# A change to a kernel

A Trainium2 kernel in raw Bass. Each change is traced through the code before it is run; then its result is given, and at the end why.

## The inputs

From the reference program:

~~~python
D_MODEL = 1024
BATCH = 1
SEQ = 512
DEPTH = 2
GLA_HEADS = 4
GLA_DK = D_MODEL // 2 // GLA_HEADS
GLA_DV = D_MODEL // GLA_HEADS
GLA_GATE_RANK = 16
GLA_TAU = 16.0
GLA_CHUNK = 64
SWA_HEADS = 16
SWA_KV_HEADS = 2
SWA_HD = 64
WINDOW = 128
SWA_BLOCK = 128
N_BUCKETS = 32
MAX_DISTANCE = 128
PEER_HEADS = 8
PEER_NKEYS = 128
PEER_NEXPERTS = PEER_NKEYS * PEER_NKEYS
PEER_QDIM = 256
PEER_TOPK = 16
PEER_TOKEN_BLOCK = 128
EPS = 1e-6
GLA_QK_W = GLA_HEADS * GLA_DK
GLA_V_W = GLA_HEADS * GLA_DV
SWA_Q_W = SWA_HEADS * SWA_HD
SWA_KV_W = SWA_KV_HEADS * SWA_HD
SPLIT_SIZES = (GLA_QK_W, GLA_QK_W, GLA_V_W, GLA_GATE_RANK, GLA_V_W, SWA_Q_W, SWA_KV_W, SWA_KV_W, D_MODEL, D_MODEL)
IN_W = GLA_QK_W * 2 + GLA_V_W * 2 + GLA_GATE_RANK + SWA_Q_W + SWA_KV_W * 2 + D_MODEL * 2
kernel_name = 'hybrid_gla_swa_peer_block'
_drawn_inputs = setup_inputs
def setup_inputs(seed: int = 0) -> dict:
    key = jax.random.key(seed)
    ks = jax.random.split(key, 21)
    f32 = jnp.float32
    nrm = lambda k, shape, s: jax.random.normal(k, shape, f32) * s
    L, D = DEPTH, D_MODEL
    return {
        'x': nrm(ks[0], (BATCH, SEQ, D), 1.0),
        'c': nrm(ks[1], (BATCH, D), 1.0),
        'w_ada': nrm(ks[2], (L, D, 6 * D), 0.5 * D ** -0.5),
        'b_ada': nrm(ks[3], (L, 6 * D), 0.02),
        'norm1_g': 1.0 + nrm(ks[4], (L, D), 0.02),
        'w_in': nrm(ks[5], (L, D, IN_W), D ** -0.5),
        'gla_gate_w2': nrm(ks[6], (L, GLA_GATE_RANK, GLA_QK_W), GLA_GATE_RANK ** -0.5),
        'gla_gate_b': nrm(ks[7], (L, GLA_QK_W), 0.1),
        'gla_norm_g': 1.0 + nrm(ks[8], (L, GLA_DV), 0.02),
        'swa_qnorm_g': 1.0 + nrm(ks[9], (L, SWA_HD), 0.02),
        'swa_knorm_g': 1.0 + nrm(ks[10], (L, SWA_HD), 0.02),
        'swa_sinks': nrm(ks[11], (L, SWA_HEADS), 0.5),
        'rel_bias': nrm(ks[12], (N_BUCKETS, SWA_HEADS), 0.2),
        'w_up_a': nrm(ks[13], (L, GLA_V_W, D), GLA_V_W ** -0.5),
        'w_up_b': nrm(ks[14], (L, SWA_Q_W, D), SWA_Q_W ** -0.5),
        'w_out': nrm(ks[15], (L, D, D), D ** -0.5),
        'norm2_g': 1.0 + nrm(ks[16], (L, D), 0.02),
        'peer_wq': nrm(ks[17], (L, D, PEER_HEADS * PEER_QDIM), D ** -0.5),
        'peer_subkeys': nrm(ks[18], (L, 2, PEER_NKEYS, PEER_QDIM // 2), (PEER_QDIM // 2) ** -0.5),
        'peer_u': nrm(ks[19], (L, PEER_NEXPERTS, D), D ** -0.5),
        'peer_v': nrm(ks[20], (L, PEER_NEXPERTS, D), 1.0),
    }
def setup_inputs(seed=0):
    import zlib
    import numpy as np
    out = dict(_drawn_inputs(seed))
    spreads = {}
    factors = {'gla_norm_g': 3.495, 'swa_qnorm_g': 7.51, 'swa_knorm_g': 6.515, 'swa_sinks': 53.692}
    for name, (base, spread) in spreads.items():
        noise = np.random.default_rng([zlib.crc32(name.encode()), seed]).standard_normal(out[name].shape)
        drawn = base * np.exp(spread * noise) if base else spread * noise
        out[name] = __import__('jax').numpy.asarray(drawn.astype(out[name].dtype))
    for name, factor in factors.items():
        out[name] = (out[name] * factor).astype(out[name].dtype)
    return out
~~~

## The kernel

This version passes the check below. Parts that the changes do not touch are left out, as marked.

~~~python
from contextlib import ExitStack
import numpy as np
import concourse.bass as bass
from concourse import mybir
ALU = mybir.AluOpType
ACT = mybir.ActivationFunctionType
F32 = mybir.dt.float32
F32R = mybir.dt.float32r
U32 = mybir.dt.uint32
AX_X = mybir.AxisListType.X
P = 128
DEPTH, SEQ, D = 2, 512, 1024
TT = SEQ // P
KC = D // P
GH, DK, DV, CHUNK = 4, 128, 256, 64
SH, HD = 16, 64
EPS = 1e-6
NEG = -1.0e30
LOWEST = -3.0e38
GLA_TAU = 16.0
PH, NK, TOPK = 8, 128, 16
PICKS = PH * TOPK
DT = TT - 1
DSEQ = DT * P
VB = 6
RING = 8
SPLITS = 4
ROW0 = 9
FIRST_PAIRS = 6
EARLY_BANDS = 10
BAND_BANKS = (0, 1, 4, 5, 6, 7)
ROOTS = (8, 9, 0, 1, 2, 3, 4, 5, 6, 7)
ROOT_BANKS = (4, 5, 6, 7, 2, 3, 6, 7, 2, 3)
LOW0 = 12
# ... lines 35 to 41 stand in the diff
U_VE = U_U + NK
N_SPLIT = U_VE + NK
N_ADA1 = 2 * KC
N_ADA2 = N_ADA - N_ADA1
RAW = 4
FILL = [None if _i % 4 == 0 else U_MIXA + 3 + _i - _i // 4 for _i in range(SH)]
PER_ITEM = 12 * 3 * KC // SH
SWAPPED = {U_OUT - 3: U_OUT - 2, U_OUT - 2: U_OUT - 3}
def held(m):
    return SWAPPED[m] if m in SWAPPED else m
def streamed_at(m):
    return N_ADA2 * (m - 2) // (U_SQ - 2), N_ADA2 * (m - 1) // (U_SQ - 2)
ORDER_OF = []
for _l in range(DEPTH):
    _o = [("w", 0), ("w", 1)]
    for _m in range(2, U_SQ):
        _o += [("a", N_ADA1 + n) for n in range(*streamed_at(_m))] + [("w", _m)]
    _o += [("w", m) for m in range(U_SQ, U_MIXB + 2)]
    for _m in range(U_MIXB + 2, U_OUT + 2, 2):
        _o += [("w", held(_m)), ("w", held(_m + 1))]
        if _l < DEPTH - 1:
# ... lines 63 to 72 left out
COLUMN_UNITS = ([(m, "act") for m in range(U_Q, U_V)] + [(m, "act") for m in range(U_SQ, U_MIXA)]
                + [(m, "act" if held(m) % 2 == 0 else "dve") for m in range(U_MIXA, U_OUT)]
                + [(m, "dve") for m in range(U_WQ, U_U)] + [(m, "act") for m in range(U_U, U_VE)])
ORDER = {m: n for n, (m, _) in enumerate(COLUMN_UNITS)}
DONE = {}
# ... lines 78 to 84 left out
def constants():
# ... lines 86 to 89 left out
    c[:, C_SCAN:C_SCAN + SEQ] = (np.arange(SEQ) % CHUNK != 0)[None, :]
    same = i[:, None] // CHUNK == i[None, :] // CHUNK
    c[:, C_CAUSAL:C_CAUSAL + P] = same & (i[:, None] <= i[None, :])
# ... lines 93 to 112 left out
def clears_by(l, p):
    first, last = PLACE[l]["w", U_SQ] - START[l], PLACE[l]["w", U_U - 8] - START[l]
    return CLEARS * min(max(p - first + 1, 0), last - first) // (last - first)
def put_after(n):
    return PUT_FIRST + n * PUT_UNITS // (DT * PICKS)
# ... lines 118 to 121 left out
class Chain:
# ... lines 123 to 131 left out
    def leave(self, count):
        assert self.n == self.per, self.n
        self.off, self.n = 0, self.saved + count * self.per
def trunk(nc, stream, x_in, c_in, cols_in, rows_in, w2_in, sub_in, rel_in, onehot_in, mask_in, const_in,
          out):
    band_d = nc.dram_tensor("band_bias", (SH, P * 384), F32, kind="Internal").ap()
    act_d = nc.dram_tensor("expert_act", (NK * P * SEQ, 1), F32, kind="Internal").ap()
    act_units = act_d.rearrange("(i j t) o -> i j (t o)", i=NK, j=P)
# ... lines 140 to 144 left out
    def at(name, kb, shape, dt=F32):
        return nc.alloc_sbuf_tensor_at(name, shape, dt, offset=base + int(kb * 1024))
# ... lines 147 to 150 left out
    h_hi = at("h_hi", 48, [P, KC, SEQ], F32R)
    h_lo = at("h_lo", 64, [P, KC, SEQ], F32R)
# ... lines 153 to 163 left out
    qT_s = at("qT_s", Z + 32, [P, 8, SEQ])
    kT_s = at("kT_s", Z + 48, [P, 2, SEQ])
    vT_s = at("vT_s", Z + 52, [P, SEQ])
    v_s = at("v_s", Z + 54, [P, TT, P])
    q_g = at("q_g", Z + 56, [P, GH, SEQ])
    k_g = at("k_g", Z + 64, [P, GH, SEQ])
    kinv = at("kinv", Z + 72, [P, GH, SEQ])
    ktail = at("ktail", Z + 80, [P, GH, TT, P])
    tmp = at("tmp", Z + 88, [P, 5, SEQ])
    attnT = at("attnT", Z + 98, [P, 2, GH, P])
    soft_odd = at("soft_odd", Z + 98, [P, SEQ])
    state = at("state", Z + 102, [P, 2, GH, DV])
    state_2 = at("state_2", 88.5, [P, GH, DV])
    w2 = at("w2", Z + 102, [16, SEQ])
    lrT = at("lrT", Z + 110, [16, SEQ])
# ... lines 179 to 181 left out
    inv_rms = at("inv_rms", Z + 110, [P, SEQ])
    spread = at("spread", Z + 104, [P, 3, P])
    squares = [at(f"square{b}", Z + kb, [P, SEQ]) for b, kb in enumerate((64, 66, 68, 70, 96, 110))]
    hf = at("hf", Z + 88, [P, 4, SEQ])
    oa_hi = at("oa_hi", Z + 56, [P, KC, SEQ], F32R)
    oa_lo = at("oa_lo", Z + 72, [P, KC, SEQ], F32R)
# ... lines 188 to 191 left out
    ob_hi = at("ob_hi", Z + 0, [P, KC, SEQ], F32R)
    ob_lo = at("ob_lo", Z + 32, [P, KC, SEQ], F32R)
    mixedT = at("mixedT", Z + 96, [P, KC, SEQ])
    sig_a = at("sig_a", 84.5, [P, 2, SEQ])
    sig = at("sig", Z + 72, [P, 4, SEQ])
    part = at("part", Z + 80, [P, 2, SEQ])
    diag = at("diag", Z + 48, [P, 16, P])
    xadd = at("xadd", Z + 56, [P, TT, SEQ])
    scores = at("scores", Z + 0, [P, TT, 16, P])
    gel = at("gel", Z + 32, [P, 2, SEQ])
    q_hi = at("q_hi", Z + 36, [P, 2, SEQ], F32R)
    q_lo = at("q_lo", Z + 40, [P, 2, SEQ], F32R)
# ... lines 204 to 206 left out
    top = at("top", Z + 48, [P, TT, 16, TOPK])
    topf = at("topf", Z + 56, [P, TT, 16, TOPK])
    rest = at("rest", Z + 60, [P, TT, 256])
    cand = at("cand", Z + 64, [P, TT, 256])
    best = at("best", Z + 68, [P, TT, PH, TOPK])
    posi = at("posi", Z + 70, [P, TT, PH, TOPK], U32)
# ... lines 213 to 216 left out
    match = at("match", Z + 76, [P, PH * TOPK, TOPK])
    pair_s = at("pair_s", Z + 84, [P, TT, 2, P])
    pair_t = at("pair_t", Z + 88, [P, TT, 2, TOPK])
    pair_i = at("pair_i", Z + 88.5, [P, TT, 2, TOPK], U32)
    pair_r = at("pair_r", Z + 89, [P, TT, 2, P])
    e_id = at("e_id", Z + 75, [P, TT, 32])
    shift = at("shift", Z + 75.5, [P, DT, 32])
# ... lines 224 to 230 left out
    gate_r = at("gate_r", Z + 26, [P, DT, PH, TOPK])
    gate_v = at("gate_v", Z + 28, [P, DT, PH, TOPK])
    gate_i = at("gate_i", Z + 29.5, [P, DT, PH, TOPK], U32)
    same = at("same", Z + 84, [P, DT * TOPK * (PICKS - TOPK)])
    gate_f = at("gate_f", Z + 106, [P, DT, PH, TOPK])
# ... lines 236 to 240 left out
    ysum = at("ysum", Z + 26, [P, DT, 512])
    g_lo = at("g_lo", Z + 36, [P, 2, 8, DSEQ], F32R)
    a_in = at("a_in", Z + 60, [P, 4, 2, DSEQ])
# ... lines 244 to 254 left out
    with ExitStack() as ctx:
# ... lines 256 to 288 left out
        gexp_in, gexp, picked_ready = sem("gexp_in"), sem("gexp"), sem("picked_ready")
        zeros_made, zeros_stored, gate_cleared = sem("zeros_made"), sem("zeros_stored"), sem("gate_cleared")
        gate_put = [sem(f"gate_put{tt}") for tt in range(DT)]
        gel_stored = [sem("gel_stored0"), sem("gel_stored1")]
        ag_loaded, w_prod, w_hi_ready, w_ready = ([sem(f"ag_loaded{b}") for b in range(4)], sem("w_prod"),
# ... lines 294 to 298 left out
        acts_got = [sem(f"acts_got{g}") for g in range(PH)]
# ... lines 300 to 331 left out
        def _(sp):
            def load(place, b):
                sp.dma_start(raw[:, b, :], stream[bass.ds(place, 1)].rearrange("o p f -> p (o f)")
                             ).then_inc(raw_loaded[b], 16)
            def load_split(l, m, b):
                sp.wait_ge(lo_ready, m + (l * U_VE - RAW + 1))
                load(m + (PLACE[l]["w", 0 + U_U] - U_U + N_ADA1), b)
# ... lines 339 to 352 left out
            def clear_gates(l, n):
                rows = gate_d[l].rearrange("(n p r f) o -> n p r (f o)", n=CLEARS, p=P, f=512)
                sp.dma_start(rows[n], zero_d.unsqueeze(1).to_broadcast([P, NK * P * DSEQ // (CLEARS * P * 512), 512])
# ... lines 356 to 393 left out
            for l in range(DEPTH):
# ... lines 395 to 414 left out
                    sp.wait_ge(band_stored, 64)
                def load_bias(h):
                    sp.dma_start(bias_s[:, h % 4, :], band_d[h, P - 1:P - 1 + P * 383].rearrange(
                        "(q s) -> q s", s=383)[:, 0:256]).then_inc(bias_loaded[h % 4], 16)
                sp.wait_ge(bias_free, l * 13 + 1)
                if l < DEPTH - 1:
                    sp.dma_start(silu_row[:], c_in).then_inc(c_loaded, 16)
                for h in range(4):
                    load_bias(h)
                load_listed(l, swa, swa + RAW)
                at_item = swa + RAW
                for g in range(SH // 2 - 2):
                    count = sum(FILL[i] is not None for i in (2 * g, 2 * g + 1))
                    load_listed(l, at_item, at_item + count)
                    at_item += count
                    sp.wait_ge(bias_free, l * 13 + 2 * g + 3)
                    load_bias(2 * g + 4)
                    load_bias(2 * g + 5)
                queries = PLACE[l]["w", U_WQ + RAW] - START[l]
                load_listed(l, at_item, queries)
# ... lines 435 to 448 stand in the diff
                    load_pair(pair, b)
# ... lines 450 to 459 stand in the diff
                    load_down(l, n)
                for b in range(4):
                    reload_pair(4 + b, b)
                for n in range(RAW, RING):
                    load_down(l, n)
                for s in range(2):
                    sp.wait_ge(gel_stored[s], 16 + (l + 1) * (NK // 2) * 16)
                for t in range(-2, NK):
                    if t + RING + 2 < NK:
                        load_down(l, t + RING + 2)
                    for j in pairs_lowered_at(t):
                        if j + 4 < NK // 2:
                            reload_pair(j + 4, j % 4)
            for tt in range(TT):
                sp.wait_ge(out_ready, tt + 1)
                sp.dma_start(out[tt * P:(tt + 1) * P, :], x[:, tt, :]).then_inc(out_stored, 16)
            sp.wait_ge(out_stored, 16 * TT)
        @block.scalar
        def _(act):
            step = Chain(act, act_step)
# ... lines 480 to 498 left out
            def column_out(l, m, dst, func=ACT.Copy):
                act.activation(dst, ps[0:dst.shape[0], ORDER[m] % 2, :], func).then_inc(col_act, 1)
# ... lines 501 to 545 left out
            def first_squares(k):
                for n, tt in enumerate((1, 2, 3, 0) if k % 2 == 0 else range(TT)):
                    if k % 2 == 0 and tt == 0:
                        act.wait_ge(x_ready, (k - 1) * TT + 1)
                    else:
                        act.wait_ge(x_half, (k - 1) // 2 * (TT + DT) + (tt + 1 if k % 2 else TT + DT))
# ... lines 552 to 612 left out
            def transposed_hi(dst, count):
                for c in range(KC):
                    act.wait_ge(tr_mm, count // 2 + c + 1)
                    copy(dst[:, c, :], ps[:, 4 + c % 4, :]).then_inc(tr_hi, 1)
            act.sem_inc(gel_stored[0], 16)
            act.sem_inc(gel_stored[1], 16)
# ... lines 619 to 627 left out
            for l in range(DEPTH):
# ... lines 629 to 642 left out
                def decays(h):
# ... lines 644 to 647 left out
                    act.activation(small[:, 40 + h * 8:48 + h * 8], tmp[:, 1, CHUNK - 1:SEQ:CHUNK], ACT.Exp,
# ... lines 649 to 740 left out
                for m in range(U_WQ, U_U):
# ... lines 742 to 750 left out
                def split_up(i, n, u):
                    act.wait_ge(raw_loaded[u % RAW], (i * (n // RAW) + ((SLOT[l]["w", U_U] + u) // RAW + 1)) * 16)
                    copy(up_hi(u), raw[:, u % RAW, :]).then_inc(hi_ready, 1)
                def experts(i, n, first, extra=None, opens=False):
                    for b in range(4):
                        u = first + b
                        act.wait_ge(unit_used, used(l, i * n + (U_U + u)))
                        act.wait_ge(gel_stored[b % 2], i * (n * 8) + 16 * (l * NK + u - b % 2) // 2 + 16)
                        act.activation(gel[:, b % 2, :], ps[:, b % 2, :], ACT.Gelu_apprx_tanh).then_inc(col_act, 1)
                        if opens and b == 0:
                            split_up(i, n, 2)
                            split_up(i, n, 3)
                        if u < LAST4 - 2:
                            split_up(i, n, u + 4)
                        elif LAST4 <= u < NK - 2:
                            split_up(i, n, u + 2)
                        elif u >= NK - 2:
                            split_down(l, u + 2 - NK)
                        if extra:
                            extra(b)
                        act.wait_ge(col_act, i * n + (l * ACT_DONE + DONE[U_U][1] + u))
                        act.dma_start(act_units[bass.ds(i * n + u, 1)].rearrange("o j t -> j (o t)"),
                                      gel[:, b % 2, :]).then_inc(gel_stored[b % 2], 16)
                def gate_exp(e0):
                    def extra(b):
                        if e0 + b in EXP_AT:
                            g = EXP_AT.index(e0 + b)
                            act.wait_ge(gexp_in, l * 4 + g + 1)
                            picks = best[:, :, 2 * g:2 * g + 2, :]
# ... lines 780 to 788 stand in the diff
                    act.wait_ge(w_prod, l * 64 + j + 1)
                    copy(g_hi[:, j // 4 % 2, j % 4 * 2:j % 4 * 2 + 2, :], a_in[:, j % 4]).then_inc(w_hi_ready, 1)
                experts(0, 4, 124, pair_hi)
                split_down(l, 2)
                split_down(l, 3)
                for n in range(NK - 1):
                    act.wait_ge(unit_used, used(l, U_VE + n))
                    if n + SPLITS < NK:
                        split_down(l, n + SPLITS)
                    elif l < DEPTH - 1 and n < NK - 2:
                        split_early(l + 1, n + SPLITS - NK)
                    if l < DEPTH - 1 and n == NK - 3:
                        load_sqrt()
                    for j in pairs_lowered_at(n + 2):
                        pair_hi(j)
                if l < DEPTH - 1:
                    first_squares(2 * l + 2)
                    second_squares(2 * l + 2, 0, TT)
        @block.gpsimd
        def _(pool):
            def split_up(l, i, n, u):
                pool.wait_ge(hi_ready, i * n + (l * N_SPLIT + U_U + u + 1))
# ... lines 811 to 816 left out
            def fetch_act(k):
                pool.indirect_dma_start(out=acts0[:, k:k + 1], out_offset=None, in_=act_d,
                                        in_offset=bass.IndirectOffsetOnAxis(ap=e_act[:, k:k + 1], axis=0)
                                        ).then_inc(acts_got[k // TOPK], 16)
            def put_gate(l, n):
                h, tt, c = n // (DT * TOPK), n // TOPK % DT, n % TOPK
                if tt == 0 and c == 0:
                    pool.wait_ge(picked_ready, l * PH + h + 1)
                if c == 0 and h:
                    pool.wait_ge(gate_put[tt], 16 * (l * PICKS + h * TOPK))
                pool.indirect_dma_start(out=gate_d[l],
                                        out_offset=bass.IndirectOffsetOnAxis(ap=gate_i[:, tt, h, c:c + 1], axis=0),
                                        in_=gate_v[:, tt, h, c:c + 1], in_offset=None
                                        ).then_inc(gate_put[tt], 16)
            def fetch_row(l, k):
                if k >= VB:
                    pool.wait_ge(row_added, l * PICKS + k - VB + 1)
                pool.indirect_dma_start(out=down[k % VB][:], out_offset=None, in_=down_d[l],
                                        in_offset=bass.IndirectOffsetOnAxis(ap=e_row[:, k:k + 1], axis=0)
                                        ).then_inc(down_got[k % VB], 16)
            for l in range(DEPTH):
                for m in range(U_U):
# ... lines 839 to 843 left out
                with pool.Fori(0, LOW0 // RAW) as i:
# ... lines 845 to 847 left out
                for n in range(DT * PICKS):
                    if put_after(n) > put_after(n - 1):
                        pool.wait_ge(unit_used, used(l, U_U + put_after(n)))
                    put_gate(l, n)
                pool.wait_ge(down_stored, (l + 1) * NK * 16)
                for s in range(2):
                    pool.wait_ge(gel_stored[s], 16 + (l + 1) * (NK // 2) * 16)
                for k in range(TOPK):
                    fetch_act(k)
                for k in range(PICKS):
                    fetch_row(l, k)
                    if k + TOPK < PICKS:
                        fetch_act(k + TOPK)
        @block.tensor
        def _(pe):
            def column_unit(bank, sta_hi, sta_lo, mov_hi, mov_lo, width=P, arriving=None, before=0):
                o = ps[0:width, bank, :]
                for c in range(KC):
                    if arriving:
                        pe.wait_ge(arriving, before + c + 1)
                    w = slice(c * P, c * P + width)
# ... lines 869 to 890 left out
            def column(l, m, mov_hi, mov_lo, width=P, arriving=None, before=0):
                pe.wait_ge(lo_ready, l * U_VE + m + 1)
                n = ORDER[m]
                if n >= 2:
                    eng, count = DONE[COLUMN_UNITS[n - 2][0]]
                    if eng == "act":
                        pe.wait_ge(col_act, l * ACT_DONE + count)
                    else:
                        pe.wait_ge(col_dve, l * DVE_DONE + count)
                column_unit(n % 2, w_hi[:, m % 2, :], w_lo[:, m % 2, :], mov_hi, mov_lo, width, arriving, before)
            def unit(l, m):
                if m in ORDER:
# ... lines 903 to 913 left out
                    column(l, m, *mov, width=16 if m == U_LR else P, **ready)
# ... lines 915 to 930 left out
            def first_units():
                def band(h, o):
                    g = 32 * (h % 4)
                    pe.matmul(o, rel[g:g + 32, h:h + 1].to_broadcast([32, P]), onehot[g:g + 32], start=True, stop=False)
# ... lines 935 to 962 left out
            def transposed(src, count):
                for c in range(KC):
                    if c >= 4:
                        pe.wait_ge(tr_done, count + c - 3)
                    for tt in range(TT):
                        mm = pe.transpose(ps[:, 4 + c % 4, tt * P:(tt + 1) * P], src[:, tt, c * P:(c + 1) * P], ident)
# ... lines 969 to 972 left out
            for l in range(DEPTH):
# ... lines 974 to 1010 left out
                for p in range(TT):
# ... lines 1012 to 1024 left out
                    between = U_SQ + 3 * p if p else U_SQ + 1
                    unit(l, between)
                    updates(l, p, 1)
                    for m in range(between + 1, min(U_SQ + 3 * p + 3, U_MIXA)):
# ... lines 1029 to 1102 left out
                def fill(i):
                    for n in range(i * PER_ITEM, (i + 1) * PER_ITEM):
# ... lines 1105 to 1108 left out
                        if n % (3 * KC) == 0:
                            pe.wait_ge(lo_ready, l * U_VE + m + 1)
                            eng, count = DONE[COLUMN_UNITS[ORDER[m] - 2][0]]
                            if eng == "act":
                                pe.wait_ge(col_act, l * ACT_DONE + count)
                            else:
                                pe.wait_ge(col_dve, l * DVE_DONE + count)
# ... lines 1116 to 1177 left out
                def experts(i, n, first, extra=None):
                    for b in range(4):
                        e = i * n + (first + b)
                        pe.wait_ge(lo_ready, e + (l * U_VE + U_U + 1))
                        pe.wait_ge(col_act, e + (l * ACT_DONE + DONE[U_U][1] - 2))
# ... lines 1183 to 1186 left out
                with pe.Fori(1, LAST4 // 4) as i:
                    experts(i, 4, 0)
                experts(0, 4, LAST4)
                def sum_group(g, s, opens=False, closes=False):
                    for u in range(8):
# ... lines 1192 to 1194 left out
                        row_unit(u % 4, 2 + u // 4 * DT, down_hi(u), down_low(u), g_hi[:, s], g_lo[:, s], DT, opens, closes,
# ... lines 1196 to 1198 left out
                with pe.Fori(1, 7) as i:
# ... lines 1200 to 1204 left out
        def _(dve):
# ... lines 1206 to 1210 left out
            def norm(k):
                scale0, shift0 = (8, 0) if k % 2 == 0 else (32, 24)
                dve.wait_ge(half_sq, k * TT)
                step(dve.tensor_scalar(small[:, 80:84], small[:, 80:84], 1.0 / D, EPS, ALU.mult, ALU.add))
                dve.wait_ge(sumsq, (k + 1) * TT)
                step(dve.scalar_tensor_tensor(out=small[:, 4:8], in0=small[:, 0:4], scalar=1.0 / D, in1=small[:, 80:84],
                                              op0=ALU.mult, op1=ALU.add))
# ... lines 1218 to 1221 left out
                for c in range(0, KC + 2, 2):
                    if c < KC:
# ... lines 1224 to 1226 left out
                        dve.tensor_scalar(hf[:, c % 4, :], ps[:, 4 + c % 4, :], mod[:, scale0 + c:scale0 + c + 1],
                                          mod[:, shift0 + c:shift0 + c + 1], ALU.mult, ALU.add).then_inc(hf_ready, 1)
# ... lines 1229 to 1236 left out
            def first_norm():
# ... lines 1238 to 1241 left out
                step(dve.tensor_scalar(small[:, 4:8], small[:, 0:4], 1.0 / D, EPS, ALU.mult, ALU.add))
# ... lines 1243 to 1263 left out
            def transposed_lo(dst, hi, count):
                for c in range(KC):
                    dve.wait_ge(tr_hi, count + c + 1)
# ... lines 1267 to 1269 left out
            def modulation_unit(w, row, n):
                dve.tensor_tensor_reduce(w, w, row[:], 1.0, 0.0, ALU.mult, ALU.add, accum_out=mod[:, n:n + 1]
# ... lines 1272 to 1281 left out
            def finish_pair(c):
                dve.wait_ge(ada_used, 2 * c + 2)
                step(tt_op(mod[:, c:c + 9:8], mod[:, c:c + 9:8], cols[:, 0, V_BADA + c:V_BADA + c + 9:8], ALU.add))
                dve.scalar_tensor_tensor(out=mod[:, 8 + c:9 + c], in0=mod[:, 8 + c:9 + c], scalar=1.0,
                                         in1=cols[:, 0, V_N1 + c:V_N1 + c + 1], op0=ALU.add, op1=ALU.mult
                                         ).then_inc(mod_ready, 1)
            def modulation(l, first, count, ready):
                dve.wait_ge(ada_used, ready)
                w = slice(first, first + count)
                step(tt_op(mod[:, w], mod[:, w], cols[:, l, V_BADA + first:V_BADA + first + count], ALU.add))
                a, v = (8, V_N1) if first == 0 else (32, V_N2)
                step(dve.scalar_tensor_tensor(out=mod[:, a:a + 8], in0=mod[:, a:a + 8], scalar=1.0,
                                              in1=cols[:, l, v:v + 8], op0=ALU.add, op1=ALU.mult))
            def decay_of(l, h):
                k = l * GH + h
                dve.wait_ge(soft, k + 1)
                step(dve.tensor_scalar(tmp[:, 1, :], ps[:, 2 + h % 2, :], cols[:, l, V_GB + h:V_GB + h + 1], 0.0,
                                       ALU.add, ALU.min))
                step(tt_op(tmp[:, 2, :], tmp[:, 1, :], soft_of(h), ALU.subtract))
                step(dve.tensor_tensor_scan(tmp[:, 1, :], const[:, C_SCAN:C_SCAN + SEQ], tmp[:, 2, :], 0.0,
                                            ALU.mult, ALU.add))
                last = tmp[:, 1, CHUNK - 1:SEQ:CHUNK].unsqueeze(2).to_broadcast([P, SEQ // CHUNK, CHUNK])
# ... lines 1304 to 1318 left out
            for l in range(DEPTH):
# ... lines 1320 to 1334 left out
                step(tt_op(r16, r16, rows[:, 0:DV].unsqueeze(1).to_broadcast([P, 16, DV]), ALU.mult))
                step(dve.memset(attnT[:], 0.0))
                dve.wait_ge(band_stored, 64)
                mask = const[:, C_CAUSAL:C_CAUSAL + P].bitcast(U32).unsqueeze(1).to_broadcast([P, GH, P])
                def update(p, half):
# ... lines 1340 to 1342 left out
                    for e in range(2 if p < TT - 1 else 1):
                        c = 2 * p + e
                        for h in (2 * half, 2 * half + 1):
# ... lines 1346 to 1348 left out
                            else:
                                ins = dve.scalar_tensor_tensor(out=state_at(c + 1, h), in0=state_at(c, h),
                                                               scalar=small[:, 40 + h * 8 + c:41 + h * 8 + c], in1=u,
                                                               op0=ALU.mult, op1=ALU.add)
# ... lines 1353 to 1356 left out
                for p in range(TT):
# ... lines 1358 to 1365 left out
                    if p == TT - 1:
                        dve.wait_ge(sq_mm, (l + 1) * 10)
                        step(dve.tensor_scalar(inv_rms[:], ps[:, 7, :], EPS, None, ALU.add))
# ... lines 1369 to 1372 left out
                    step(dve.tensor_scalar(small[:, 76:80], small[:, 72:76], 1.0 / DV, EPS, ALU.mult, ALU.add))
# ... lines 1374 to 1382 left out
                for g in range(4):
                    r = slice(32 * g, 32 * g + 32)
                    ins = dve.tensor_copy(spread[r].rearrange("k r (a b) -> k (r a) b", b=HD),
                                          ident[r, 32 * g:32 * g + 6].unsqueeze(2).to_broadcast([32, 6, HD]))
# ... lines 1387 to 1391 left out
                def rooted(first, last):
                    for n in range(first, last):
                        t = ROOTS[n]
                        src = qT_s[:, t, :] if t < 8 else kT_s[:, t - 8, :]
                        g = cols[:, l, V_QN:V_QN + 1] if t < 8 else cols[:, l, V_KN:V_KN + 1]
                        dve.wait_ge(root_mm, l * 10 + n + 1)
                        dve.scalar_tensor_tensor(out=src, in0=src, scalar=g, in1=ps[:, ROOT_BANKS[n], :], op0=ALU.mult,
# ... lines 1399 to 1404 left out
                def normalise(i):
# ... lines 1406 to 1408 left out
                    step(tt_op(den, den, small[:, w + 8:w + 12], ALU.add))
# ... lines 1410 to 1414 left out
                for i in range(SH):
# ... lines 1416 to 1421 left out
                    if half == 0:
# ... lines 1423 to 1425 left out
                        tt_op(lg[:, :, 0, P:2 * P], lp[:, :, 0, P:2 * P], bias[:, :, P:2 * P], ALU.add)
                        step(tt_op(lg[:, :, 1, :], lp[:, :, 1, :], bias, ALU.add))
                    else:
                        step(tt_op(lg, lp, bias.unsqueeze(2).to_broadcast([P, 2, 2, 256]), ALU.add))
# ... lines 1430 to 1432 left out
                    step(dve.tensor_reduce(small[:, w:w + 4], logits_of(i), AX_X, ALU.max))
# ... lines 1434 to 1460 left out
                for c in range(KC):
# ... lines 1462 to 1472 left out
                    tt_op(mixedT[:, c, :], mixedT[:, c, :], part[:, c % 2, :], ALU.add).then_inc(mixed_sum, 1)
# ... lines 1474 to 1482 left out
                for m in range(U_OUT, U_WQ):
                    if (m - U_OUT) % 4 == 3:
                        dh = (m - U_OUT) // 4
                        w = slice(dh * 512, dh * 512 + 512)
                        for tt in range(TT):
                            if tt < TT - 1:
                                dve.wait_ge(tile_done, l * (2 * TT - 2 + DT - 1) + dh * (TT - 1) + tt + 1)
                            else:
                                dve.wait_ge(unit_used, used(l, m))
                            mult = tt_op(xadd[:, tt, :], ps[:, 4 + tt, :], grow[:, 0, w], ALU.mult)
                            if dh == 0:
                                mult.then_inc(row_dve, 1)
                                dve.wait_ge(row_dve, l * TT + tt + 1)
                                tt_op(x[:, tt, w], x[:, tt, w], xadd[:, tt, :], ALU.add).then_inc(x_half, 1)
                            else:
                                step(mult)
                                tt_op(x[:, tt, w], x[:, tt, w], xadd[:, tt, :], ALU.add).then_inc(x_ready, 1)
                dve.wait_ge(x_ready, (2 * l + 1) * TT)
                norm(2 * l + 1)
                query_lower(l, 1)
                if l < DEPTH - 1:
# ... lines 1504 to 1510 stand in the diff
                        dve.wait_ge(lo_ready, l * U_VE + U_U + LOW0)
                    if lowered < NK:
                        dve.wait_ge(hi_ready, l * N_SPLIT + U_U + lowered + 1)
# ... lines 1514 to 1537 stand in the diff
                    top16(lambda j: scores[:, j, n, :], lambda j: pair_r[:, j, side, :], lambda j: top[:, j, n, :],
                          lambda j: pair_i[:, j, side, :], TT)
                    dve.tensor_copy(topf[:, :, n, :], pair_i[:, :, side, :])
                sides = 0
                for m in range(U_WQ, U_U):
                    n = m - U_WQ
                    dve.wait_ge(qhi_ready, l * 16 + n + 1)
                    tt_op(q_lo[:, n % 2, :], ps[:, ORDER[m] % 2, :], q_hi[:, n % 2, :].bitcast(F32), ALU.subtract
                          ).then_inc(col_dve, 1)
                    if n:
                        sub_keys(sides)
# ... lines 1549 to 1569 stand in the diff
                        src = posi[:, :, hs, :].rearrange("p t h k -> p t (h k)")
                        if side == 0:
                            step(dve.tensor_scalar(tiles_of(half_i[:]), src, 4, None, ALU.logical_shift_right))
                        else:
# ... lines 1574 to 1587 stand in the diff
                    step(dve.scalar_tensor_tensor(out=gate_f[:, :, hs, :].rearrange("p t h k -> p t (h k)"), in0=e_id[:, 1:TT, :],
                                                  scalar=float(DSEQ), in1=shift[:], op0=ALU.mult, op1=ALU.add))
                    dve.tensor_copy(gate_i[:, :, hs, :], gate_f[:, :, hs, :])
                    own = slice(32 * g, 32 * g + 32)
                    dve.tensor_copy(e_row[:, own], e_id[:, 0, :])
                    step(dve.tensor_scalar(e_act[:, own], e_id[:, 0, :], float(SEQ), const[:, C_TOKEN:C_TOKEN + 1],
                                           ALU.mult, ALU.add))
# ... lines 1595 to 1622 stand in the diff
                                            None, ALU.add)
                step(ins)
# ... lines 1625 to 1637 stand in the diff
                    b = j % 4
                    dve.wait_ge(ag_loaded[b], 32 * (l * 16 + j // 4 + 1))
                    tt_op(a_in[:, b], a_in[:, b], g_in[:, b], ALU.mult).then_inc(w_prod, 1)
                def pair_lo(j):
                    g, kk = j // 4, j % 4
                    dve.wait_ge(w_hi_ready, l * 64 + j + 1)
                    tt_op(g_lo[:, g % 2, 2 * kk:2 * kk + 2, :], a_in[:, kk], g_hi[:, g % 2, 2 * kk:2 * kk + 2, :].bitcast(F32),
                          ALU.subtract).then_inc(w_ready, 1)
                def split_down(n):
                    dve.wait_ge(hi_ready, l * N_SPLIT + U_VE + n + 1)
                    tt_op(down_low(n), down_raw(n), down_hi(n).bitcast(F32), ALU.subtract).then_inc(down_lo, 1)
                even = ps[:, 0:2, :].rearrange("p a b -> p (a b)")
                def add_row(k):
                    row, w, o = down[k % VB][:], gate0[:, k:k + 1], y0[:] if k % 2 else even
                    dve.wait_ge(down_got[k % VB], 16 * (l * len(range(k % VB, PICKS, VB)) + k // VB + 1))
                    if k < 2:
                        dve.tensor_scalar(o, row, w, None, ALU.mult).then_inc(row_added, 1)
                    else:
                        dve.wait_ge(row_added, l * PICKS + k - 1)
                        dve.scalar_tensor_tensor(out=o, in0=row, scalar=w, in1=o, op0=ALU.mult, op1=ALU.add
                                                 ).then_inc(row_added, 1)
                finished = x_ready if l < DEPTH - 1 else out_ready
                lower_next()
                for j in range(4):
                    product(j)
                lower_next()
                lower_next()
                pair_lo(0)
                lower_next()
# ... lines 1667 to 1672 left out
                for n in range(NK):
# ... lines 1674 to 1677 left out
                    while rows_n < PICKS and row_unit_of(rows_n) <= n:
                        if rows_n % TOPK == 0:
                            h = slice(rows_n, rows_n + TOPK)
                            dve.wait_ge(acts_got[rows_n // TOPK], 16 * (l + 1) * TOPK)
# ... lines 1682 to 1688 left out
                    if n == NK - 4:
                        dve.wait_ge(unit_used, used(l, U_VE + NK - 5))
                        step(tt_op(ysum[:], ps[:, 2:5, :], grow[:, 1, 0:512].unsqueeze(1).to_broadcast([P, DT, 512]),
                                   ALU.mult))
                        tt_op(x[:, 1:TT, 0:512], x[:, 1:TT, 0:512], ysum[:], ALU.add).then_inc(x_half, DT)
                        dve.wait_ge(x_half, (l + 1) * (TT + DT))
                dve.wait_ge(row_added, (l + 1) * PICKS)
                step(tt_op(y0[:], y0[:], even, ALU.add))
                step(tt_op(y0[:], y0[:], grow[:, 1, :], ALU.mult))
                tt_op(x[:, 0, :], x[:, 0, :], y0[:], ALU.add).then_inc(finished, 1)
                for tt in range(1, TT):
                    if tt < TT - 1:
                        dve.wait_ge(tile_done, l * (2 * TT - 2 + DT - 1) + 2 * TT - 2 + tt)
# ... lines 1702 to 1704 left out
                    tt_op(x[:, tt, 512:], x[:, tt, 512:], ysum[:, tt - 1, :], ALU.add).then_inc(finished, 1)
# ... lines 1706 to 1708 left out
_INS = ["stream", "x", "c", "cols", "rows", "w2", "sub", "rel", "onehot", "mask", "const"]
def lay_out(x, c, w_ada, b_ada, norm1_g, w_in, gla_gate_w2, gla_gate_b, gla_norm_g, swa_qnorm_g, swa_knorm_g,
            swa_sinks, rel_bias, w_up_a, w_up_b, w_out, norm2_g, peer_wq, peer_subkeys, peer_u, peer_v):
    f = np.float32
    def columns(w):
        n = w.shape[1] // P
        return w.reshape(KC, P, n, P).transpose(2, 1, 0, 3).reshape(n, P, 1024)
    def rows(w):
        k, n = w.shape[0] // 256, w.shape[1] // 512
# ... lines 1718 to 1726 left out
    for l in range(DEPTH):
# ... lines 1728 to 1735 left out
        for (kind, k), place in PLACE[l].items():
            if kind == "a":
                stream[N_ADA1 + place] = ada_units[l if k >= N_ADA1 else l + 1, k]
            elif k < U_U:
                stream[N_ADA1 + place] = split[k]
        o = N_ADA1 + PLACE[l]["w", U_U]
# ... lines 1742 to 1747 left out
    return {
        "stream": stream, "x": x.reshape(TT, P, D).transpose(1, 0, 2),
        "c": np.broadcast_to(c.reshape(1, D), (P, D)), "cols": cols, "rows": row,
        "w2": gla_gate_w2, "sub": peer_subkeys.transpose(0, 3, 1, 2).reshape(DEPTH, P, 256), "rel": rel_bias,
        "onehot": bucket_onehot(), "mask": band_mask(), "const": constants(),
    }
def kernel(**inputs):
# ... lines 1755 to 1759 left out
    for name in _INS:
        a = np.ascontiguousarray(laid[name])
        arrays[f"in_{name}_dram"] = a
        args.append(nc.dram_tensor(f"in_{name}_dram", a.shape, mybir.dt.from_np(a.dtype), kind="ExternalInput").ap())
    args.append(nc.dram_tensor("out_0_dram", (SEQ, D), F32, kind="ExternalOutput").ap())
    trunk(nc, *args)
    r = _run(nc, [arrays], core_ids=[0])
    return r.results[0]["out_0_dram"].reshape(1, SEQ, D)
~~~

## The check

Each version is built for the chip and then run in the instruction-level simulator with its race detector on. The run must end, and the outputs must be finite and agree with the reference within bounds. A version can fail by a data race, a semaphore race, a deadlock, NaN or inf, wrong values, a read of memory that it has not written, or a refusal by the build. The simulator fills memory that was never written with NaN and refuses most reads of bytes that still belong to an earlier tile.

## Change 1, to the kernel above

~~~diff
--- before.py
+++ after.py
@@ -35,7 +35,8 @@
 EXP_AT = (7, 20, 37, 55)
 CLEARS = 48
 LAST4 = NK - 4
-PUT_FIRST, PUT_UNITS = 9, 112
+PUT_FIRST, PUT_UNITS = 9, 110
+STRIDE = 3700
 N_ADA = 6 * KC
 U_Q, U_K, U_LR, U_V, U_R, U_SQ, U_SK, U_SV, U_MIXA, U_MIXB = 0, 4, 8, 9, 17, 25, 33, 35, 36, 52
 U_OUT, U_WQ, U_U = 68, 76, 92
@@ -435,14 +436,24 @@
                 sp.wait_ge(h_ready, (2 * l + 2) * KC)
                 sp.dma_start(sub_raw[:], sub_in[l]).then_inc(sub_loaded, 16)
                 load_listed(l, queries, queries + RAW)
+                def load_acts(pair, b):
+                    sp.dma_start(a_in[:, b], act_units[bass.ds(pair * 2, 2), :, P:SEQ].rearrange("i j t -> j i t")
+                                 ).then_inc(ag_loaded[b], 16)
                 for m in range(U_WQ + 2 * RAW, U_U + 124):
                     load_split(l, m, m % RAW)
                     if 0 <= m - U_U < NK - COPIES_M:
                         copy_down(l, COPIES_M + m - U_U)
+                    if m == U_U + 121:
+                        sp.wait_ge(picked_ready, (l + 1) * PH)
+                        for s in range(2):
+                            sp.wait_ge(gel_stored[s], 16 * (l * (NK // 2) + 12) + 16)
+                        for b in range(4):
+                            load_acts(b, b)
                 def load_pair(pair, b):
+                    load_acts(pair, b)
+                    load_gates(pair, b)
+                def load_gates(pair, b):
                     src = bass.ds(pair * 2, 2)
-                    sp.dma_start(a_in[:, b], act_units[src, :, P:SEQ].rearrange("i j t -> j i t")
-                                 ).then_inc(ag_loaded[b], 16)
                     sp.dma_start(g_in[:, b], gate_units[l][src].rearrange("i j t -> j i t")).then_inc(ag_loaded[b], 16)
                 def reload_pair(pair, b):
                     sp.wait_ge(w_ready, pair + (l * (NK // 2) - 3))
@@ -450,10 +461,8 @@
                 load_split(l, U_U + 124, 0)
                 for tt in range(DT):
                     sp.wait_ge(gate_put[tt], (l + 1) * PICKS * 16)
-                for s in range(2):
-                    sp.wait_ge(gel_stored[s], 16 * (l * (NK // 2) + 12) + 16)
                 for b in range(4):
-                    load_pair(b, b)
+                    load_gates(b, b)
                 for n in range(125, NK):
                     load_split(l, U_U + n, n % RAW)
                 for n in range(RAW):
@@ -780,9 +789,9 @@
                             act.activation(picks, picks, ACT.Exp).then_inc(gexp, 1)
                     return extra
                 experts(0, 4, 0, opens=True)
-                for e0 in range(4, 56, 4):
+                for e0 in range(4, 72, 4):
                     experts(0, 4, e0, gate_exp(e0))
-                with act.Fori(14, 30) as i:
+                with act.Fori(18, 30) as i:
                     experts(i, 4, 0)
                 experts(0, 4, 120)
                 def pair_hi(j):
@@ -1504,7 +1513,7 @@
                     modulation(l + 1, 0, N_ADA1, ada_count(l, N_ADA1 - 1))
                 dve.wait_ge(subhi_ready, l + 1)
                 tt_op(sub_lo[:], sub_raw[:], sub_hi[:].bitcast(F32), ALU.subtract).then_inc(sub_ready, 1)
-                lowered = LOW0
+                lowered, passed = LOW0, 0
                 def lower_next():
                     nonlocal lowered
                     if lowered == LOW0:
@@ -1514,24 +1523,33 @@
                         tt_op(up_lo(lowered), raw[:, lowered % RAW, :], up_hi(lowered).bitcast(F32), ALU.subtract
                               ).then_inc(lo_ready, 1)
                         lowered += 1
-                def top16(vals, rest_v, tops, idx, count, between=lambda: None):
+                def pace(elements):
+                    nonlocal passed
+                    passed += elements
+                    if passed >= STRIDE:
+                        passed -= STRIDE
+                        lower_next()
+                def no_pace(elements):
+                    pass
+                def top16(vals, rest_v, tops, idx, count, between=no_pace):
+                    width = vals(0).shape[-1] * 3 // 2
                     for j in range(count):
                         ins = dve.max(tops(j)[:, 0:8], vals(j))
                     settle(ins)
-                    between()
+                    between(count * width)
                     for j in range(count):
                         ins = dve.match_replace(rest_v(j), tops(j)[:, 0:8], vals(j), LOWEST)
                     settle(ins)
-                    between()
+                    between(count * width)
                     for j in range(count):
                         ins = dve.max(tops(j)[:, 8:16], rest_v(j))
                         dve.max_index(idx(j)[:, 0:8], tops(j)[:, 0:8], vals(j))
                     settle(ins)
-                    between()
+                    between(2 * count * width)
                     for j in range(count):
                         ins = dve.max_index(idx(j)[:, 8:16], tops(j)[:, 8:16], rest_v(j))
                     settle(ins)
-                    between()
+                    between(count * width)
                 def sub_keys(n):
                     side = n % 2
                     dve.wait_ge(score_ready, l * 16 + n + 1)
@@ -1549,21 +1567,23 @@
                         sides += 1
                 for n in range(sides, 16):
                     sub_keys(n)
-                def experts_of(h, between=lambda: None):
+                def experts_of(h, between=no_pace):
                     for tt in range(TT):
                         ins = tt_op(cand[:, tt, :].rearrange("p (a b) -> p a b", a=TOPK),
                                     top[:, tt, 2 * h, :].unsqueeze(2).to_broadcast([P, TOPK, TOPK]),
                                     top[:, tt, 2 * h + 1, :].unsqueeze(1).to_broadcast([P, TOPK, TOPK]), ALU.add)
                     settle(ins)
+                    between(TT * 512)
                     top16(lambda j: cand[:, j, :], lambda j: rest[:, j, :], lambda j: best[:, j, h, :],
                           lambda j: posi[:, j, h, :], TT, between)
                 iota16 = const[:, C_IOTA:C_IOTA + TOPK].unsqueeze(1).to_broadcast([P, PICKS, TOPK])
                 def tiles_of(a):
                     return a.rearrange("p (t k) -> p t k", t=TT)
-                def choose(g, between=lambda: None):
+                def choose(g, between):
                     hs = slice(2 * g, 2 * g + 2)
                     tops = gden[:, 8:16].rearrange("p (t h) -> p t h", t=TT)
                     step(dve.tensor_copy(tops, best[:, :, hs, 0]))
+                    print("sub", g, lowered)
                     tt_op(best[:, :, hs, :], best[:, :, hs, :], tops.unsqueeze(3).to_broadcast([P, TT, 2, TOPK]), ALU.subtract
                           ).then_inc(gexp_in, 1)
                     for side in range(2):
@@ -1574,14 +1594,15 @@
                             step(dve.tensor_scalar(tiles_of(half_i[:]), src, 15, None, ALU.bitwise_and))
                         step(dve.tensor_copy(half_f[:], half_i[:]))
                         step(tt_op(match[:], iota16, half_f[:].unsqueeze(2).to_broadcast([P, PICKS, TOPK]), ALU.is_equal))
-                        between()
+                        between(3000)
                         for hh in range(2):
                             m = match[:].rearrange("p (t h k) a -> p t h k a", t=TT, h=2)[:, :, hh]
                             keys = topf[:, :, 2 * (2 * g + hh) + side, :]
                             ins = tt_op(m, m, keys.unsqueeze(2).to_broadcast([P, TT, TOPK, TOPK]), ALU.mult)
                         step(ins)
+                        between(2500)
                         step(dve.tensor_reduce(picked[:, side, :], match[:], AX_X, ALU.add))
-                        between()
+                        between(2200)
                     ids = e_id[:].rearrange("p t k -> p (t k)")
                     step(dve.scalar_tensor_tensor(out=ids, in0=picked[:, 0, :], scalar=float(NK), in1=picked[:, 1, :],
                                                   op0=ALU.mult, op1=ALU.add))
@@ -1595,28 +1616,30 @@
                 def weigh(g):
                     hs = slice(2 * g, 2 * g + 2)
                     sums = gden[:, 0:8].rearrange("p (t h) -> p t h", t=TT)
+                    print("weigh", g, lowered)
                     dve.wait_ge(gexp, l * 4 + g + 1)
                     step(dve.tensor_reduce(sums, best[:, :, hs, :], AX_X, ALU.add))
                     step(dve.reciprocal(sums, sums))
                     share = sums.unsqueeze(3).to_broadcast([P, TT, 2, TOPK])
                     tt_op(gate0[:, 32 * g:32 * g + 32].rearrange("p (h k) -> p h k", h=2), best[:, 0, hs, :], share[:, 0], ALU.mult)
                     step(tt_op(gate_r[:, :, hs, :], best[:, 1:TT, hs, :], share[:, 1:TT], ALU.mult))
-                def merge(h, between=lambda: None):
+                def merge(h, between):
                     own, n = gate_v[:, :, h, :], h * TOPK
                     if h == 0:
                         dve.tensor_copy(own, gate_r[:, :, h, :]).then_inc(picked_ready, 1)
                         return
-                    both = [P, DT, TOPK, n]
-                    hit = same[:, :DT * TOPK * n].rearrange("p (t k m) -> p t k m", t=DT, k=TOPK)
-                    mine = gate_f[:, :, h, :].unsqueeze(3).to_broadcast(both)
-                    earlier = gate_f[:, :, 0:h, :].rearrange("p t h k -> p t (h k)").unsqueeze(2).to_broadcast(both)
-                    weights = gate_r[:, :, 0:h, :].rearrange("p t h k -> p t (h k)").unsqueeze(2).to_broadcast(both)
-                    step(tt_op(hit, mine, earlier, ALU.is_equal))
-                    between()
-                    step(tt_op(hit, hit, weights, ALU.mult))
-                    between()
-                    step(dve.tensor_reduce(own, hit, AX_X, ALU.add))
-                    between()
+                    both = [P, TOPK, n]
+                    for tt in range(DT):
+                        hit = same[:, tt * TOPK * n:(tt + 1) * TOPK * n].rearrange("p (k m) -> p k m", k=TOPK)
+                        mine = gate_f[:, tt, h, :].unsqueeze(2).to_broadcast(both)
+                        earlier = gate_f[:, tt, 0:h, :].rearrange("p h k -> p (h k)").unsqueeze(1).to_broadcast(both)
+                        weights = gate_r[:, tt, 0:h, :].rearrange("p h k -> p (h k)").unsqueeze(1).to_broadcast(both)
+                        step(tt_op(hit, mine, earlier, ALU.is_equal))
+                        between(TOPK * n + 100)
+                        step(tt_op(hit, hit, weights, ALU.mult))
+                        between(TOPK * n + 100)
+                        step(dve.tensor_reduce(own[:, tt], hit, AX_X, ALU.add))
+                        between(TOPK * n + 100)
                     tt_op(own, own, gate_r[:, :, h, :], ALU.add).then_inc(picked_ready, 1)
                 for tt in range(DT):
                     ins = dve.tensor_scalar(shift[:, tt, :], const[:, C_TOKEN:C_TOKEN + 1].to_broadcast([P, 32]), float(tt * P),
@@ -1625,13 +1648,19 @@
                 if l == 0:
                     dve.wait_ge(zeros_stored, 16)
                 for g in range(4):
-                    pace = lower_next if g else lambda: None
-                    experts_of(2 * g, pace)
-                    experts_of(2 * g + 1, pace)
-                    choose(g, pace)
+                    paced = pace if g else no_pace
+                    experts_of(2 * g, paced)
+                    experts_of(2 * g + 1, paced)
+                    choose(g, paced)
+                    if g == 0:
+                        lower_next()
                     weigh(g)
-                    merge(2 * g, pace)
-                    merge(2 * g + 1, pace)
+                    if g == 0:
+                        lower_next()
+                    merge(2 * g, paced)
+                    merge(2 * g + 1, paced)
+                    if g == 0:
+                        lower_next()
                 while lowered < 124:
                     lower_next()
                 def product(j):
~~~

### Trace

1. Hunks in order.
 - Constants: `PUT_UNITS` 112 to 110, new `STRIDE = 3700`. `EXP_AT = (7, 20, 37, 55)` is unchanged context.
 - SP: the `a_in` half of `load_pair` becomes `load_acts`. Its first four calls move into the split loop at `m == U_U + 121`, behind `picked_ready` and `gel_stored`; `load_gates` keeps the `g_in` half.
 - ACT: unrolled expert loop to 72, `Fori(18, 30)`.
 - DVE: `pace(elements)` replaces one `lower_next` per `between()`; `top16`, `experts_of`, `choose` and `merge` pass counts.
 - `choose` and `weigh` gain Python `print` calls.
 - `merge` runs per tile `tt` on slices of `same`.
 - Group 0 gets three explicit `lower_next()` calls.

2. `PUT_UNITS`: `put_after(383)` = 9 + 383*110//384 = 9 + 109 = 118, so the gate scatter waits for units up to 118 of 128. `put_gate` is fed by `picked_ready`. Nothing upstream of those units waits on a gate scatter in the printed lines; `load_gates` does, after `load_split(l, U_U + 124, 0)`. Closed.

3. ACT loops: units 0 to 3, then 4 to 71, then i = 18..29 gives 72 to 119, then 120 to 127. All 128 appear once. `gate_exp` only fires at units in `EXP_AT`, all at or below 55, so the longer unroll adds no Exp.

4. Early `load_acts`: does `a_in` (Z+60, 4*2*384*4 = 12288 bytes, to Z+72) overwrite `rest`, `cand`, `best`, `posi` while they are live? SP waits `picked_ready, (l + 1) * PH`, incremented for the last time by `merge(7)` on DVE. `weigh(3)`, the last reader of `best`, stands earlier and closes with `step(...)`. The first four pairs are units 0 to 7; the wait 16*(l*64 + 12) + 16 on both `gel_stored` covers 12 stores per slot, 24 units. The consumer `product` waits `ag_loaded[b]` at 32 per pair, and act plus gate loads still give 16 + 16. The full count is what the Trainium skill's DMA page requires before data counts as landed. This order holds.

5. `merge` per tile: for h = 1, n = 16, slices of 256 at 0, 256, 512. For h = 7, n = 112, the last slice ends at 3*16*112 = 5376 = DT*TOPK*(PICKS-TOPK), the size of `same`. `own[:, tt]` is [P, 16], the reduction result of [P, 16, n]. Each operation in the loop over `tt` goes through `step`, and the operands are SBUF. Shapes agree.

6. The relation between `lowered` and the Exp handshake. ACT, at unit u, runs `act.wait_ge(unit_used, used(l, i * n + (U_U + u)))`, activates, `split_up(u + 4)`, then, if u = `EXP_AT[g]`, waits `gexp_in, l * 4 + g + 1` and increments `gexp`. DVE increments `gexp_in` in `choose(g)` and waits `gexp, l * 4 + g + 1` in `weigh(g)`.
 PE's expert unit e waits `lo_ready, e + (l * U_VE + U_U + 1)`. So `weigh(g)` is only satisfiable if units 0..`EXP_AT[g]` are already lowered: `lowered >= EXP_AT[g] + 1`. In the other direction, `lower_next` before `gexp_in` may go at most through unit `EXP_AT[g] + 4`.

7. The version before, as a check of that relation: group 0 stays at 12 (need 8). Group 1: eight `between` calls give 20 at the subtraction, four more give 24 at `weigh(1)` (need 21). Merges add 6: 30. Group 2: 38, then 42 (need 38). Merges: 48. Group 3: 56, then 60 (need 56). All satisfied, so the relation agrees with the passing code.

8. New group 0: `lowered` is 12 through `choose(0)`. The call after it gives 13; it needs `hi_ready` for unit 12, split by ACT at unit 8, past the Exp at 7, whose `gexp_in` has been given. `weigh(0)` has its 8 units. The two further calls give 14 and 15. `passed` is still 0, since `no_pace` was used.

9. New costs. In `top16` on `cand`, width = 256*3//2 = 384 and count = 4: 1536 + 1536 + 3072 + 1536 = 7680. `experts_of` adds 4*512 = 2048, giving 9728; two give 19456. `choose`: 2*(3000 + 2500 + 2200) = 15400. Every call is below 3700, so one subtraction keeps `passed` under `STRIDE`, and `lowered` = 15 + floor(sum/3700).

10. Group 1: at the subtraction 19456 gives 5, lowered 20 (limit 25). At `weigh(1)`, 34856 gives 9, lowered 24 (need 21). Passes. `merge(2)`: n = 32, 9 calls of 612 = 5508. `merge(3)`: n = 48, 9 of 868 = 7812. Sum 48176, floor 13, lowered 28.

11. Group 2: 48176 + 19456 = 67632, floor 18, lowered 33 at the subtraction (limit 42). `choose(2)` adds 15400: 83032, and 22*3700 = 81400, 23*3700 = 85100, floor 22, lowered 37 at `weigh(2)`. Need: 38. Units 0 to 36 are lowered; unit 37 is not.

12. Does anything else raise `lo_ready` for unit 37? Pool's expert splitting is `Fori(0, LOW0 // RAW)`, three trips of four, units 0 to 11; its other loop is `range(U_U)`. From `LOW0` on, the `lo_ready` increments belong to `lower_next`. DVE's next `lower_next` stands in `merge(4)`, after `weigh(2)`, and DVE issues in order. Only `group 0` has an explicit call between `choose` and `weigh`. The PE lines 1183 to 1186 are left out, but the printed `lo_ready` wait with e = 37 already demands U_U + 38 and has U_U + 37.

13. The cycle: DVE waits `gexp >= l*4 + 3`; ACT has not reached Exp 2, waiting `unit_used` for unit 37; PE waits `lo_ready` for unit 37; DVE would raise it only after its wait. This happens in layer 0 on every schedule. Group 3 would miss as well: merges 4 and 5 (n = 64, 80) add 9*1124 + 9*1380 = 22536, so `weigh(3)` has 140424, floor 37, lowered 52 against a need of 56.

14. Weighing: the SP move, the tile-wise merge and the loop bounds hold as printed. The pacing slows lowering while `EXP_AT` keeps positions 37 and 55. The cyclic wait at `weigh(2)` is independent of timing and is short by exactly one unit. No earlier fault was found, so the forecast is a deadlock.

Verdict before the run: it deadlocks (chance of passing: 3 in 100).

### Result

The version deadlocked.

~~~text
DeadlockException: Deadlock detected!
simulate(): machine quiescent with 11 timeline(s) still parked — deadlock:
  Core 0: PL waits for PE, PE waits for PL.
  The program has branches, so an instruction said to be still to come may never run.
  Core 0: PL is stuck at I-7578 (RegisterMove, just before kernel.py:836): unit_used (Sem107) is 131 and must be >= 132. PE I-15323 (Matmult, kernel.py:880) adds 1 on each pass of its loop, and PE is stuck in that loop at I-15328; 207 more instructions would add to it.
  Core 0: PE is stuck at I-15328 (RegisterAlu, just before kernel.py:878): lo_ready (Sem106) is 129 and must be >= 130. PL I-9432 (TensorTensor, kernel.py:824) would add 1, but comes 1093 instructions after I-7578, where PL is stuck; 302 more instructions would add to it.
  Core 0: SP is stuck at I-700 (DMACopy, kernel.py:335): lo_ready (Sem106) is 129 and must be >= 130. PL I-9432 (TensorTensor, kernel.py:824) would add 1, but comes 1093 instructions after I-7578, where PL is stuck; 302 more instructions would add
~~~

## Trying a fix

Step 12 found this fault. PE's `lo_ready` 129 is 92 + 37, so unit 37 is unlowered; 130 is its wait. SP misses the same 130. Pool misses 132 on `unit_used`. The message is cut after SP, before DVE and ACT. `EXP_AT` must follow `STRIDE`; step 13's position 55 needs the same cure.

~~~diff
--- before.py
+++ after.py
@@ -33,5 +33,5 @@
 ROOT_BANKS = (4, 5, 6, 7, 2, 3, 6, 7, 2, 3)
 LOW0 = 12
-EXP_AT = (7, 20, 37, 55)
+EXP_AT = (7, 20, 32, 47)
 CLEARS = 48
 LAST4 = NK - 4
~~~

At the subtractions of groups 2 and 3 `lowered` is 33 and 48, within the limits 37 and 52 that positions 32 and 47 set. At `weigh` it is 37 and 52, against needs of 33 and 48. Group 1 keeps 20 and 24. `STRIDE`, the early loads and the tile-wise merge stay. The remaining risk is a left-out use of `EXP_AT`, or a race in the moved `a_in` loads that the deadlock hid; both look small. Chance of passing: 87 in 100.

The patched version passed the check.

The pass confirms that positions 32 and 47 close the deadlock and that no further fault shows behind it; it was not run on a chip. The patch cures the fault, adds no wait and gives up no hunk. The early loads and tile-wise `merge` were not tested alone. "`EXP_AT` must follow `STRIDE`" is too strong: by count, `STRIDE = 3400` gives 39 and 56, also enough. The forecast's left-out use of `EXP_AT` was a guess.

## Why change 1 failed

The code's waits give the rule: when DVE halts at `dve.wait_ge(gexp, l * 4 + g + 1)`, every unit from 12 through `EXP_AT[g]` must already be lowered, because DVE itself lowers the units past 11; Pool lowers units 0 to 11 and does not wait for DVE to do so. Before the change, one `lower_next` per `between()` kept `lowered` at 24, 42 and 60 for groups 1 to 3. A chip would hang too, since the semaphore cycle is independent of timing (not run).

The trace in hindsight. The forecast was right, and by the real cause. Steps 11 to 13 decided it, and their sums hold when recounted.

Step 12 took Pool's "three trips of four" from a loop whose body is left out; the count at which the message stopped fits it, and settles that step's doubt about other raisers of `lo_ready`. The second miss named in step 13, at `weigh(3)`, was never reached; the patched version needs only 48 there and has 52.

To carry over. When a change slows work interleaved with a handshake, recount how much is done at each blocking wait and compare it with the fixed positions (here `EXP_AT`) where the other engine answers.
